# A change to a kernel

A Trainium2 kernel in raw Bass. Each change is traced through the code before it is run; then its result is given, and at the end why.

## The inputs

From the reference program:

~~~python
D_MODEL = 1024
BATCH = 1
SEQ = 256
DEPTH = 2
CTX_LEN = 256
GRID_W = 64
N_EVEN = (DEPTH + 1) // 2
N_ODD = DEPTH // 2
A_GROUPS = 4
A_GROUP_DIM = 128
A_WIDTH = A_GROUPS * A_GROUP_DIM
A_CHUNK = 128
B_HEADS = 4
B_HEAD_DIM = 128
B_WIDTH = B_HEADS * B_HEAD_DIM
B_CONV = 3
GDN_CHUNK = 64
AB_SPLITS = (A_WIDTH, 2 * A_WIDTH, 2 * A_WIDTH + 3 * B_WIDTH, 2 * A_WIDTH + 4 * B_WIDTH,
             2 * A_WIDTH + 4 * B_WIDTH + 2 * B_HEADS)
AB_IN = 2 * A_WIDTH + 4 * B_WIDTH + 4 * B_HEADS
AB_MIX = A_WIDTH + B_WIDTH
C_HEADS = 8
C_NOPE = 128
C_ROPE = 64
C_VDIM = 128
C_Q_LORA = 384
C_KV_LORA = 256
C_IN = C_Q_LORA + C_KV_LORA + C_ROPE
Q_BLOCK = 128
ROPE_THETA = 10000.0
D_FF = 2816
FFN_CONV = 3
EPS = 1e-6
DEPTH_2 = 1
HEAD_DIM = 64
MIX_WIDTH = D_MODEL
N_HEADS_A = (MIX_WIDTH // 2) // HEAD_DIM
N_HEADS_B = (MIX_WIDTH // 2) // HEAD_DIM
D_NOPE = HEAD_DIM
D_ROPE = HEAD_DIM // 2
KV_RANK = 2 * HEAD_DIM
V_DIM = HEAD_DIM
IDX_HEADS = 8
IDX_DIM = HEAD_DIM
TOPK_MAX = 256
def setup_inputs(seed=0):
    out = dict(first_inputs(seed))
    for name, value in second_inputs(seed + 1).items():
        if name != "x":
            out[name + "_2"] = value
    return out
def setup_inputs(seed=0):
    import zlib
    import numpy as np
    out = dict(_drawn_inputs(seed))
    spreads = {}
    factors = {'a_ln_g': 5.429,
     'a_ln_b': 7.828,
     'b_norm_g': 3.759,
     'mla_q_norm_g': 8.0,
     'mla_kv_norm_g': 4.925,
     'kv_norm_g_2': 8.0,
     'norm_cross_g_2': 8.0,
     'norm_mem_g_2': 8.0,
     'norm_mlp_g_2': 9.67,
     'norm_final_g_2': 7.434}
    for name, (base, spread) in spreads.items():
        noise = np.random.default_rng([zlib.crc32(name.encode()), seed]).standard_normal(out[name].shape)
        drawn = base * np.exp(spread * noise) if base else spread * noise
        out[name] = __import__('jax').numpy.asarray(drawn.astype(out[name].dtype))
    for name, factor in factors.items():
        out[name] = (out[name] * factor).astype(out[name].dtype)
    return out
~~~

## The kernel

This version passes the check below. Parts that the changes do not touch are left out, as marked.

~~~python
import math
from contextlib import ExitStack
import concourse.bass as bass
from concourse import mybir
P = 128
D = 1024
KC = D // P
SEQ = 256
T2 = 2 * SEQ
D_FF = 2816
FC = D_FF // P
D_FF_2 = 4096
# ... lines 13 to 44 left out
B0, T0 = {}, {}
_b = _t = 0
for _name, _nb, _nt in STAGES:
    B0[_name], T0[_name] = _b, _t
# ... lines 49 to 56 left out
SUMMED = ("n1_0", "n2_0", "n1_1", "n2_1", "mix", "final1", "cross", "mlp", "final2")
EARLY = KC - 2
# ... lines 59 to 219 left out
def two_blocks_kernel(nc, x_in, mem_in, a_head, a_stream, cond_rows, w_stream, cols, gdn_tables, late_tables, ident, ws_t, bs_row, ln_rows, w_uk, w_uv, out):
# ... lines 221 to 224 left out
    with ctx:
# ... lines 226 to 254 left out
        HH = place("h_high", [P, KC, T2], F32R)
        HL = place("h_low", [P, KC, T2], F32R)
# ... lines 257 to 290 left out
        QKV = place("qkv", [P, 12, T2])
        UV = place("uv", [P, 8, T2])
        GATE = place("gate", [P, 4, T2])
# ... lines 294 to 314 left out
        S = place("state", [P, 2, HEADS, P])
# ... lines 316 to 384 left out
        def wh(n):
            return WH[:, slot(n), :] if slot(n) < 2 else WH2[:, slot(n) - 2, :]
        def wl(n):
            return WL[:, slot(n), :] if slot(n) < 2 else WL2[:, slot(n) - 2, :]
        PL = [ctx.enter_context(nc.psum_tensor(f"proj{i}", [P, 512], F32)) for i in range(2)]
# ... lines 390 to 402 left out
        def sem(name):
            return ctx.enter_context(nc.semaphore(name))
# ... lines 405 to 412 left out
        w_high, w_low, pe_done, tile_out, a_used = map(sem, ("w_high_ready", "w_low_ready", "pe_done", "tile_out", "a_used"))
# ... lines 414 to 422 left out
        G = {n: sem(n) for n in names}
        sc_w, sc_v, sc_s, sc_state, sc_o, sc_out, sc_sd = ([sem(f"{n}{d}") for d in range(2)] for n in (
# ... lines 425 to 445 left out
        LAT = slice(SEQ, T2)
        CTX = slice(0, SEQ)
# ... lines 448 to 501 left out
        def _(pe):
            mm = nc.tensor.matmul
            def mm3(out_, wh, wl, xh, xl, first, last):
                mm(out_, wh, xh, start=first, stop=False)
                mm(out_, wh, xl, start=False, stop=False)
                return mm(out_, wl, xh, start=False, stop=last)
            def weights(n, off=0):
                pe.wait_ge(w_low, n + 1 + off)
            def free_bank(t, off=0):
                pe.wait_ge(tile_out, t + 1 + off)
            def tile(n, t, x, width, off=0):
# ... lines 513 to 517 left out
                last.then_inc(pe_done, 1)
            def first_tiles(name, x, width, ready, order=None):
                n, t = B0[name], T0[name]
                behind = 3 if lead(name) == 2 else 2
                order = order or [(j, k) for step in range(KC + behind) for j, k in ((0, step), (1, step - behind)) if 0 <= k < KC]
                for j, k in order:
                    if k == 0:
                        weights(n + j)
                        free_bank(t + j)
                    if j == 0:
                        pe.wait_ge(*ready(k))
                    w = slice(k * P, (k + 1) * P)
                    last = mm3(PL[(t + j) % 2][:, 0:width], wh(n + j)[:, w], wl(n + j)[:, w], HH[:, k, x], HL[:, k, x], k == 0, k == KC - 1)
                    if k == KC - 1:
                        last.then_inc(pe_done, 1)
            def h_ready(name):
                return lambda k: (n_lo, NORM_S0[name] + k + 1)
            def norm_sum(name, c=0, count=1):
                _, nch, width = NORMS[NORM_I[name]]
                chunks = [0, *range(EARLY, nch)] if name in SUMMED else range(nch)
# ... lines 538 to 595 left out
            def key_products(st, tl):
                tok = slice(st * SEQ + tl * P, st * SEQ + (tl + 1) * P)
# ... lines 598 to 601 left out
            for t in range(GATES, 25):
                tile(t, t, slice(0, T2), T2)
# ... lines 604 to 628 left out
            def values_keys(st, k):
                if k in TURNS[st]:
                    tl = TURNS[st].index(k)
                    pe.wait_ge(G["gb_e"], 8 * st + 8)
                    tok = slice(st * SEQ + tl * P, st * SEQ + (tl + 1) * P)
# ... lines 634 to 636 left out
                    elif st:
                        pe.wait_ge(G["on_n"], 2)
                    for h in range(HEADS):
                        nc.tensor.transpose(PL[0][:, h * P:(h + 1) * P], QKV[:, 8 + h, tok], ID[:])
                    for h in range(HEADS):
                        last = nc.tensor.transpose(PL[1][:, h * P:(h + 1) * P], QKV[:, 4 + h, tok], ID[:])
                    last.then_inc(G["gv_t"], 1)
            def spatial_gate(k):
                if k in (12, 14):
                    for t in (k - 12, k - 11):
# ... lines 647 to 651 left out
                        for g in range(4):
                            last = nc.tensor.transpose(PL[t % 2][:, g * P:(g + 1) * P], UV[:, 4 + g, t * P:(t + 1) * P], ID[:])
                        last.then_inc(G["vt_t"], 1)
            def spatial_products(k):
                if 4 <= k < 8:
# ... lines 657 to 662 left out
                    for g in range(4):
                        o = PL[t % 2][:, g * P:(g + 1) * P]
                        last = mm(o, UV[:, 4 + g, t * P:(t + 1) * P], WS[:, g, :], start=True, stop=True)
# ... lines 666 to 684 left out
            for st in range(2):
# ... lines 686 to 765 left out
                for k in range(2):
# ... lines 767 to 779 left out
                    for d in range(2):
# ... lines 781 to 783 left out
                            pe.wait_ge(sc_v[d], n)
                        if n < 3:
                            for h in range(HEADS):
                                last = mm(bank(2 + d, 4, P)[:, h, :], KD[:, q, h, :], new[:, h, :], start=True, stop=True)
                            last.then_inc(sc_s[d], 1)
                    for d in range(2):
                        q = 2 * chunk_tile(k, d) + d
                        new = VN[:, d, :, :] if n else UU[:, q, :, :]
# ... lines 792 to 801 stand in the diff
                for s in range(4):
                    tile(B0["out0"] + s, T0["out0"] + s, slice(0, T2), T2, 4 * i)
            norm_sum("n2_0")
            def up(layer, x, width):
                name = f"up{layer}"
                first_tiles(name, x, width, h_ready(f"n2_{layer}"))
                for s in (2, 3):
                    tile(B0[name] + s, T0[name] + s, x, width)
# ... lines 810 to 812 left out
            def down(layer, ah, al, width):
                name = f"dn{layer}"
                def one(m, i, per, first):
                    t = T0[name] + m
                    free_bank(t, per * i)
                    for k in range(FC):
                        n, w = B0[name] + 3 * m + k // 8, slice(k % 8 * P, (k % 8 + 1) * P)
                        if k % 8 == 0:
                            weights(n, 3 * per * i)
                        if first:
                            pe.wait_ge(act_lo, FC * layer + k + 1)
                        last = mm3(PL[t % 2][:, 0:width], wh(n)[:, w], wl(n)[:, w], ah[:, k, :], al[:, k, :], k == 0, k == FC - 1)
                        if k % 8 == 7 or k == FC - 1:
                            last.then_inc(pe_done, 1)
# ... lines 827 to 837 left out
            def project(name, x, width, ready=None, loops=2, beside=None):
                if ready:
                    first_tiles(name, x, width, ready)
# ... lines 841 to 848 left out
            up(0, slice(0, T2), T2)
            down(0, AH0, AL0, T2)
            norm_spread("n1_1")
            first_tiles("in1", LAT, SEQ, h_ready("n1_1"))
            for m in range(2, 6):
                x = LAT if m < 3 else slice(0, T2)
# ... lines 855 to 860 left out
            def chunks(name, per, xh, xl, ready, beside=None):
                done = -1
                for m in range(dict((s, n) for s, _, n in STAGES)[name]):
                    t = T0[name] + m
                    free_bank(t)
                    for k in range(per):
                        n, w = B0[name] + (m * per + k) // 8, slice((m * per + k) % 8 * P, ((m * per + k) % 8 + 1) * P)
                        if n != done:
                            weights(n)
# ... lines 870 to 872 left out
                        last = mm3(PL[t % 2][:, 0:xh.shape[2]], wh(n)[:, w], wl(n)[:, w], xh[:, k, :], xl[:, k, :], k == 0, k == per - 1)
                    last.then_inc(pe_done, 1)
                    if beside:
                        beside(m)
            def moving(name, xh, xl, x0, some, toks, per_tile):
                for b in some:
                    n = B0[name] + b
                    weights(n)
                    first, final = b % per_tile == 0, b % per_tile == per_tile - 1
                    for tok in range(toks):
                        t = T0[name] + (b // per_tile) * toks + tok
                        if first:
                            free_bank(t)
                        for kk in range(2):
                            k = 2 * (b % per_tile) + kk
                            x = slice(x0 + tok * P, x0 + (tok + 1) * P)
                            w = slice(kk * 512, (kk + 1) * 512)
                            o = PL[t % 2][:]
                            mm(o, xh[:, k, x], wh(n)[:, w], start=(first and kk == 0), stop=False)
                            mm(o, xh[:, k, x], wl(n)[:, w], start=False, stop=False)
                            last = mm(o, xl[:, k, x], wh(n)[:, w], start=False, stop=(final and kk == 1))
                        last.then_inc(pe_done, 1)
            chunks("uq", 3, CQH, CQL, "cq", lambda m: norm_spread("ckv") if m == 2 else None)
            norm("mem")
            chunks("ukv_k", 2, CKH, CKL, "ckv")
# ... lines 898 to 965 left out
            def mla_scores(a, banks):
                h, qt = a // 4 * 2, a // 2 % 2
                q = slice(qt * P, (qt + 1) * P)
                for i, o in enumerate(banks):
                    mm(o[:], MQ[:, h + i, q], KN[:, h + i, :], start=True, stop=False)
                for i, o in enumerate(banks):
# ... lines 972 to 978 left out
            project("out1", LAT, SEQ, lambda k: (A["at_y"], k // 2 + 1))
            norm("n2_1")
            up(1, LAT, SEQ)
# ... lines 982 to 985 left out
            for c, x in ((10, CTX), (8, LAT)):
# ... lines 987 to 1071 left out
            def out2_products(part):
                n, t = B0["out2"], T0["out2"]
                for i, (j, k) in enumerate(out2_order[part]):
                    if i == 0:
                        weights(n + j)
                        free_bank(t + j)
                        pe.wait_ge(A["at_y"], DSA.e0 + 1 + part)
                    w = slice(k * P, (k + 1) * P)
                    last = mm3(PL[(t + j) % 2][:, 0:SEQ], wh(n + j)[:, w], wl(n + j)[:, w], HH[:, k, LAT], HL[:, k, LAT], k == 4, k == 3)
                    if k == 3:
                        last.then_inc(pe_done, 1)
# ... lines 1083 to 1085 left out
            for s in (2, 3):
                tile(B0["out2"] + s, T0["out2"] + s, LAT, SEQ)
            with pe.Fori(1, 2) as i:
                for s in range(4):
                    tile(B0["out2"] + s, T0["out2"] + s, LAT, SEQ, 4 * i)
            project("xq", CTX, SEQ, h_ready("cross"), beside="cross")
            pe.wait_ge(n_std, NORM_I["cross"] + 1)
            pe.wait_ge(tile_out, T0["xo"] + 2)
            def cross_scores(h, qt, o):
                q = slice(qt * P, (qt + 1) * P)
# ... lines 1096 to 1104 left out
            project("xo", LAT, SEQ, lambda k: (A["at_y"], CRS.e0 + k // 2 + 1))
            project("up2", CTX, SEQ, h_ready("mlp"), 8, beside="mlp")
            norm_spread("mlp")
            def down2(i):
                for m in range(2):
                    t = T0["dn2"] + m
                    free_bank(t, 2 * i)
                    for k in range(32):
                        n, w = B0["dn2"] + 4 * m + k // 8, slice(k % 8 * P, (k % 8 + 1) * P)
                        if k % 8 == 0:
                            weights(n, 8 * i)
                        if m == 0:
                            pe.wait_ge(act_lo, 2 * FC + k + 1)
                        last = mm3(PL[t % 2][:, 0:SEQ], wh(n)[:, w], wl(n)[:, w], AH2[:, k, :], AL2[:, k, :], k == 0, k == 31)
                        if k % 8 == 7:
                            last.then_inc(pe_done, 1)
# ... lines 1121 to 1124 left out
        def _(sp):
# ... lines 1126 to 1136 left out
            def load_cols(g):
                m = slice(2 * g, 2 * g + 2)
                sp.dma_start(A16[:, m, :], a_head[m].rearrange("m p n -> p m n")).then_inc(a_first[g], 16)
            def load_rows(g):
                m = slice(2 * g, 2 * g + 2)
# ... lines 1142 to 1165 left out
            with sp.Fori(0, 3) as i:
                for s in range(4):
                    next_w(B0["out0"] + s, 4 * i)
# ... lines 1169 to 1187 left out
            for k in range(0, KC, 4):
                sp.wait_ge(n_xn, NORM_X0["final2"] + k + 4)
                sp.dma_start(out[:, k:k + 4, :], X[:, k:k + 4, LAT]).then_inc(out_done, 16)
            sp.wait_ge(out_done, 32)
        @block.gpsimd
        def _(pool):
# ... lines 1194 to 1199 left out
            def sum_early(*names):
                for k in range(1, EARLY):
                    for j, name in enumerate(names):
# ... lines 1203 to 1211 left out
            def decayed(st, q):
                tl, z = q // 2, 4 * st + q
                tok = slice(st * SEQ + tl * P, st * SEQ + (tl + 1) * P)
# ... lines 1215 to 1218 left out
                nc.gpsimd.tensor_tensor(q_decayed(st, q), QKV[:, 0:HEADS, tok], ER[:, z % 2, :, :], ALU.mult).then_inc(G["gb_q"], 1)
            for q in range(4):
                decayed(0, q)
            for st in range(2):
# ... lines 1223 to 1225 left out
                for k, (lev, q) in enumerate(LEVELS):
# ... lines 1227 to 1248 left out
                    if st and k in (8, 10, 12, 14):
                        t = k // 2 - 4
                        x = slice(t * P, (t + 1) * P)
                        pool.wait_ge(G["sp_b"], t + 1)
                        nc.gpsimd.tensor_tensor(UV[:, 0:4, x], UV[:, 0:4, x], UV[:, 4:8, x], ALU.mult).then_inc(G["sp_y"], 1)
                    if st == 0 and 24 <= k < 28:
                        t = k - 24
                        x = UV[:, 4:8, t * P:(t + 1) * P]
# ... lines 1257 to 1262 stand in the diff
            sum_early("n1_1")
            pool.wait_ge(tile_out, T0["dn0"] + KC + 2)
            pool.dma_start(LTAB[:], late_tables).then_inc(late_in, 16)
            pool.wait_ge(n_xn, NORM_X0["n1_1"] + 8)
            pool.dma_start(X[:, :, CTX], mem_in).then_inc(mem_ready, 16)
            sum_early("n2_1")
            sum_early("mix", "final1")
            pool.wait_ge(tile_out, T0["dn1"] + KC + 2)
# ... lines 1271 to 1275 left out
            for i in range(4):
                rows = slice(32 * i, 32 * i + 32)
# ... lines 1278 to 1280 left out
        UVF = UV[:].rearrange("p a b -> p (a b)")
        PJF = PJ[:].rearrange("p a b -> p (a b)")
        QCF = QC[:].rearrange("p a b -> p (a b)")
        QKVF = QKV[:].rearrange("p a b -> p (a b)")
# ... lines 1285 to 1287 left out
        def norm_src(name, k):
# ... lines 1289 to 1294 left out
            if name == "mem":
                return X[:, k, CTX]
            return X[:, k, :] if NORMS[NORM_I[name]][2] == T2 else X[:, k, LAT]
        def norm_dst(name, k, low):
            if name in NORM_OUT:
                return NORM_OUT[name][low][:, k, :]
            x = CTX if name in ("mem", *UNSCALED) else LAT if NORMS[NORM_I[name]][2] == SEQ else slice(0, T2)
            return (HL if low else HH)[:, k, x]
        def streams(name):
            return [(CTX, 0), (LAT, 1)] if NORMS[NORM_I[name]][2] == T2 else [(CTX, 1)]
        @block.scalar
        def _(act):
# ... lines 1307 to 1312 left out
            def split(n, off=0):
# ... lines 1314 to 1316 left out
                if n >= 2:
                    act.wait_ge(pe_done, DONE_BLOCK[slot_before(n)] + off)
                f(wh(n), RAW[:, n % 4, :], ACT.Copy).then_inc(w_high, 1)
            def done(t, off=0):
                act.wait_ge(pe_done, DONE_TILE[t] + off)
# ... lines 1322 to 1339 left out
            def norm_high(name, some=None):
# ... lines 1341 to 1343 left out
                for k in some or range(nch):
# ... lines 1345 to 1351 left out
                    else:
                        f(norm_dst(name, k, 0), TMP[:, k, 0:width], ACT.Copy).then_inc(n_hi, 1)
# ... lines 1354 to 1366 left out
            def residuals(name, per, then):
                norm_start("mix" if then == "final1" else then)
                for m in range(KC + 1):
                    if m:
                        if then in UNSCALED:
                            act.wait_ge(tile_out, T0[name] + m + 2)
                            f(norm_dst(then, m - 1, 0), X[:, m - 1, LAT], ACT.Identity, scale=col(then, m - 1)).then_inc(n_hi, 1)
# ... lines 1374 to 1379 left out
            def conv_in(t, k, cv, taps, width, it=0, per=0):
                act.wait_ge(pe_done, DONE_TILE[t] + per * it)
                act.wait_ge(conv_done, cv + k + 1 + per * it)
                n = width // SEQ
                f(XP[:, k % 2, 0:n, 1:SEQ + 1], PL[t % 2][:, 0:width].rearrange("p (s t) -> p s t", s=n), ACT.Copy)
                f(C1[:, k % 2, 0:width], PL[t % 2][:, 0:width], ACT.Identity, scale=C[:, ds(taps + 3 * k + 1 + 3 * per * it, 1)]).then_inc(tile_out, 1)
# ... lines 1386 to 1397 left out
            for g in range(2):
# ... lines 1399 to 1402 left out
                f(MR[0:2, g, :], MROWS[g][0:2, :], ACT.Copy).then_inc(m_rows, 1)
            for j in range(2):
                f(SM[:, j:j + 1], col("one"), ACT.Copy).then_inc(tile_out, 1)
            norm_high("n1_0")
            for t in range(GATES):
# ... lines 1408 to 1410 left out
                f(QKV[:, t, :], C1[:, t % 2, :], ACT.Silu).then_inc(silu_done, 1)
                if t < 8:
                    act.wait_ge(silu_done, t + 1)
                    f(squared(t), QKV[:, t, :], ACT.Square).then_inc(G["l2_sq"], 1)
            act.wait_ge(silu_done, 12)
            def gate_rows():
                done(GATES)
                act.wait_ge(G["g_rows"], 1)
                f(GA[0:8, :], PL[0][0:8, :], ACT.Identity, bias=C[0:8, COL_AT["dt_bias"]:COL_AT["dt_bias"] + 1])
                link(f(GT[32:40, :], PL[0][32:40, :], ACT.Sigmoid))
                f(SM[:, 2:3], col("one"), ACT.Copy).then_inc(tile_out, 1)
# ... lines 1422 to 1432 left out
            for t in range(GATES, 25):
# ... lines 1434 to 1442 left out
                elif t < GATE_AT:
                    done(t)
                    f(UV[:, t - UV_AT, :], PL[t % 2][:], ACT.Gelu).then_inc(tile_out, 1)
                else:
                    done(t)
                    f(GATE[:, t - GATE_AT, :], PL[t % 2][:], ACT.Silu).then_inc(tile_out, 1)
# ... lines 1449 to 1451 left out
            def values(st, k):
                for tl, at in enumerate(TURNS[st]):
                    if k - at in (1, 2):
                        y, d = 2 * st + tl, k - at - 1
                        act.wait_ge(G["gv_t"], y + 1)
                        for h in range(HEADS):
                            last = f(VB[:, 2 * tl + d, h, :], PL[0][:, h * P:(h + 1) * P], ACT.Identity, scale=GTOK[:, y, 32 + 4 * d + h:33 + 4 * d + h])
                        last.then_inc(G["gv_vb"], 1)
            def spatial_gate(k):
                if k in (13, 15):
                    for t in (k - 13, k - 12):
                        act.wait_ge(G["vt_t"], t + 1)
                        f(UV[:, 4:8, t * P:(t + 1) * P], PL[t % 2][:].rearrange("p (a b) -> p a b", a=4), ACT.Copy, accum_out=SM[:, 50 + t:51 + t]).then_inc(G["vt_out"], 1)
                if k in (17, 18):
                    act.wait_ge(G["ln_mean"], 1)
                    for t in (2 * k - 34, 2 * k - 33):
                        if t:
                            act.wait_ge(G["ln_sq"], t)
                        f(STD[:].rearrange("p (a b) -> p a b", a=4), UV[:, 4:8, t * P:(t + 1) * P], ACT.Square, bias=SM[:, 54 + t:55 + t], accum_out=SM[:, 58 + t:59 + t]).then_inc(G["ln_sq"], 1)
# ... lines 1471 to 1473 left out
                if 20 <= k < 24:
                    t = k - 20
                    x = UV[:, 4:8, t * P:(t + 1) * P]
                    act.wait_ge(G["ln_r"], 2)
                    f(x, x, ACT.Identity, scale=SM[:, 58 + t:59 + t], bias=SM[:, 54 + t:55 + t]).then_inc(G["ln_n"], 1)
            def out_squares(st):
                f(ONQ[:], QKV[:, 8:12, st * SEQ:(st + 1) * SEQ], ACT.Square).then_inc(G["on_sq"], 1)
# ... lines 1481 to 1488 left out
            for st in range(2):
                for q in range(4 if st else 0):
                    prelim_exp(1, q)
                for k in range(4, NSTEP):
# ... lines 1493 to 1495 left out
                    x = slice(0, P) if k < NSTEP - 4 else last_half(k % 4)
                    f(M1[x, k % 2, :, :], BK[k % 2][x, 0:4 * 64].rearrange("p (h j) -> p h j", h=HEADS), ACT.Copy).then_inc(G["lv_m1"], 1)
                    if 22 <= k < 26:
# ... lines 1499 to 1502 left out
                        for x in HALVES:
                            last = f(TU[x, q, :, x], TH[x, q, :, :], ACT.Copy)
# ... lines 1505 to 1507 left out
                for q in range(4):
                    act.wait_ge(G["uw_ready"], 4 * st + q + 1)
                    f(UU[:, q, :, :], bank(2 + 2 * (q % 2), 4, P), ACT.Copy).then_inc(G["u_out"], 1)
                n, k = st + 1, 1 - st
                act.wait_ge(G["gb_q"], 4 * st + 4)
                for d in range(2):
                    act.wait_ge(sc_state[d], n)
                    for h in range(HEADS):
                        last = f(SD[:, d, h, :], S[:, d, h, :], ACT.Copy, scale=GE[:, 2 * st + chunk_tile(k, d), d, h:h + 1])
                    last.then_inc(sc_sd[d], 1)
# ... lines 1518 to 1531 stand in the diff
                cv, taps = 12 + 2 * FC * layer, COL_AT["fconv"] + 2 * FC * 3 * layer
                ahf = ah[:].rearrange("p a b -> p (a b)")
                def more(s, i):
                    split(B0[name] + s + lead(name), 4 * i)
                def taps_of(s, i):
                    conv_in(T0[name] + s, s, cv, taps, width, i, 4)
                def silu(p, i):
                    act.wait_ge(conv_done, cv + 2 * p + 3 + 4 * i)
                    f(SG[:, 0:width], C1[:, 0, 0:width], ACT.Silu).then_inc(silu_done, 1)
                def high(p, i):
                    act.wait_ge(act_done, FC * layer + p + 1 + 2 * i)
                    f(ahf[:, ds(p * width + 2 * width * i, width)], A32[:, 0:width], ACT.Copy).then_inc(act_hi, 1)
# ... lines 1544 to 1572 left out
            def copy_to(name, flat, width):
                def evac(s, i):
                    done(T0[name] + s, 4 * i)
                    f(flat[:, ds(s * width + 4 * width * i, width)], PL[(T0[name] + s) % 2][:, 0:width], ACT.Copy).then_inc(tile_out, 1)
# ... lines 1577 to 1580 left out
            for m, o in enumerate([CQ[:, 0, :], CQ[:, 1, :], CQ[:, 2, :], CKV[:, 0, :], CKV[:, 1, :], KR[:]]):
                split(B0["in1"] + m + lead("in1"))
                done(T0["in1"] + m)
                f(o, PL[(T0["in1"] + m) % 2][:, 0:o.shape[1]], ACT.Copy).then_inc(tile_out, 1)
# ... lines 1585 to 1596 left out
            def walk(name, place_of, beside=None):
                nb, nt = next((b, t) for s, b, t in STAGES if s == name)
                events = [(DONE_BLOCK[B0[name] + b], 0, b) for b in range(nb)] + [(DONE_TILE[T0[name] + t], 1, t) for t in range(nt)]
                for _, is_tile, j in sorted(events):
                    if is_tile:
                        o = place_of(j)
                        done(T0[name] + j)
                        f(o, PL[(T0[name] + j) % 2][:, 0:o.shape[1]], ACT.Copy).then_inc(tile_out, 1)
# ... lines 1605 to 1619 left out
            def attend(ly, out_bank, out_chunks):
                for a in range(ly.steps):
                    w = ly.kt * P
                    if 2 <= a < ly.n + 2:
# ... lines 1624 to 1627 left out
                        f(PT[:, p % 2, 0:ly.kt, :], BK[2 + p % 2][:, 0:w].rearrange("p (k q) -> p k q", k=ly.kt), ACT.Copy).then_inc(A["at_pt"], 1)
# ... lines 1629 to 1634 left out
                    if a >= ly.lag and (a - ly.lag) % ly.per == 0:
                        e = (a - ly.lag) // ly.per
                        act.wait_ge(A["at_o"], ly.a0 + ly.per * (e + 1))
                        f(out_chunks(HH, e), out_bank(e), ACT.Copy).then_inc(A["at_hi"], 1)
            def pair_step(ly, a, out_bank, out_chunk):
                if 2 <= a < ly.n + 2:
# ... lines 1641 to 1644 left out
                    f(PT[:, p % 2, 0:2 * nk, :], BK[2 + p % 2][:, 0:2 * nk * P].rearrange("p (k q) -> p k q", k=2 * nk), ACT.Copy).then_inc(A["at_pt"], 1)
# ... lines 1646 to 1652 left out
                if ly is DSA and a >= 5 and a % 2 == 1 and (a - 5) // 2 < 4:
# ... lines 1654 to 1657 left out
                    f(OL[:, e % 2, :, :], BK[4 + e % 2][:, 0:T2].rearrange("p (i q) -> p i q", i=2), ACT.Copy).then_inc(A["ol_out"], 1)
                if a >= ly.lag and (a - ly.lag) % ly.per == 0:
# ... lines 1660 to 1664 left out
                    f(out_chunk(HH, e), out_bank(e), ACT.Copy).then_inc(A["at_hi"], 1)
            attend(MLA, lambda e: BK[4 + e % 2][:, 0:512].rearrange("p (c q) -> p c q", c=2), lambda h, e: h[:, 2 * e:2 * e + 2, LAT])
# ... lines 1667 to 1676 left out
            for m in range(22):
                split(B0["in2"] + m + lead("in2"))
                done(T0["in2"] + m)
                f(PJ[:, m, :], PL[(T0["in2"] + m) % 2][:, 0:SEQ], ACT.Copy).then_inc(tile_out, 1)
# ... lines 1681 to 1689 left out
            for b in range(4):
# ... lines 1691 to 1693 left out
                if b == 3:
                    for m in range(2):
                        t = T0["in2_v"] + m
                        done(t)
                        f(VBK[:, m, :], PL[t % 2][:], ACT.Copy).then_inc(tile_out, 1)
                    act.wait_ge(A["ct_t"], 1)
                    f(CTK[:], BK[5][:, 0:SEQ].rearrange("p (k c) -> p k c", k=2), ACT.Copy).then_inc(A["ct_out"], 1)
                index_relu(b)
            for j in range(SIDE):
                if j < 8:
                    split(B0["xk"] + j + lead("xk"))
                    done(T0["xk"] + j)
                    f(KCR[:, j, :], PL[(T0["xk"] + j) % 2][:, 0:SEQ], ACT.Copy).then_inc(tile_out, 1)
                else:
                    split(B0["xv"] + j - 8 + lead("xv"))
                    if j % 4 == 3:
                        for m in (2 * (j // 12), 2 * (j // 12) + 1):
                            t = T0["xv"] + m
                            done(t)
                            f(VC[:, m % 2, m // 2 * 512:(m // 2 + 1) * 512], PL[t % 2][:], ACT.Copy).then_inc(tile_out, 1)
                index_relu(4 + j)
                if j < 4:
                    for h in (2 * j, 2 * j + 1):
                        act.wait_ge(A["ql_m"], h + 1)
                        f(QL[:, h, :], latent_bank(h)[:, 0:SEQ], ACT.Copy).then_inc(A["ql_out"], 1)
                if j >= DIL_AT:
                    pair_step(DIL, j - DIL_AT, lambda e: BK[4 + e][:].rearrange("p (c q) -> p c q", c=2), lambda h, e: h[:, 4 + 2 * e:6 + 2 * e, LAT])
# ... lines 1721 to 1723 left out
            for s in range(8):
                split(B0["xq"] + s + lead("xq"))
                done(T0["xq"] + s)
                f(QC[:, s, :], PL[(T0["xq"] + s) % 2][:, 0:SEQ], ACT.Copy).then_inc(tile_out, 1)
# ... lines 1728 to 1732 left out
            def up2_tile(s, i):
# ... lines 1734 to 1737 left out
                f(C1[:, s % 2, 0:SEQ], PL[t % 2][:, 0:SEQ], ACT.Relu).then_inc(tile_out, 1)
# ... lines 1739 to 1749 left out
        def _(dve):
# ... lines 1751 to 1756 left out
            def low(n, off=0):
# ... lines 1758 to 1760 left out
                v.tensor_tensor(wl(n), RAW[:, n % 4, :], wh(n), ALU.subtract).then_inc(w_low, 1)
# ... lines 1762 to 1805 left out
            def two_norms():
# ... lines 1807 to 1818 left out
                for k in range(KC + 1):
                    if k < KC:
                        v.scalar_tensor_tensor(TMP[:, k, CTX], X[:, k, LAT], gain[:, k:k + 1], BK[0][:, CTX], ALU.mult, ALU.mult).then_inc(n_xn, 1)
                    if k:
                        dve.wait_ge(n_hi, NORM_S0["mix"] + k)
                        v.tensor_tensor(norm_dst("mix", k - 1, 1), TMP[:, k - 1, CTX], norm_dst("mix", k - 1, 0), ALU.subtract).then_inc(n_lo, 1)
# ... lines 1825 to 1831 left out
            def add(name, m, gate, width, it=0, per=0):
                t = T0[name] + m
                blocks = DONE_TILE[T0[name] + 1] - DONE_TILE[T0[name]]
                dve.wait_ge(pe_done, DONE_TILE[t] + blocks * per * it)
                for x, s in ([(CTX, 0), (LAT, 1)] if width == T2 else [(LAT, 1)]):
                    o = XF[:, ds(m * T2 + x.start + per * T2 * it, SEQ)]
                    y = PL[t % 2][:, x if width == T2 else CTX]
# ... lines 1839 to 1846 left out
            for m in range(A_FIRST - A_COLS):
# ... lines 1848 to 1850 left out
                for s, o in enumerate((PROD0[:], w)):
# ... lines 1852 to 1866 left out
            def mod_tile(j, cond, products, off=0):
                dve.wait_ge(a_landed[j % 2], 16 * (j // 2 + 1) + 8 * off)
                w = AR[:, j % 2, :]
                for s, o in enumerate((products[:], w)):
# ... lines 1871 to 1880 left out
            def decays(st, q):
# ... lines 1882 to 1885 left out
                for h in range(HEADS):
                    last = v.scalar_tensor_tensor(DT[:, z % 2, h, :], rows_banks(st, q)[0][:, h * P:(h + 1) * P], CP[:, 2 * st + tl, d, h:h + 1], gtab("neg", d), ALU.subtract, ALU.add)
# ... lines 1888 to 1902 left out
            for t in range(GATES, 24):
# ... lines 1904 to 1922 left out
                if t == 16:
# ... lines 1924 to 1931 left out
                    link(v.tensor_tensor(CP[:], cum, by_k, ALU.subtract))
                    v.tensor_tensor(BE, cum, by_k, ALU.add)
                    v.tensor_tensor(EK, total, CP[:], ALU.subtract)
                    v.tensor_copy(GE, total)
                    v.tensor_tensor(BR, by_k, by_q, ALU.subtract).then_inc(G["g_cum"], 1)
# ... lines 1937 to 1943 left out
            def keys(st, k):
                for tl, at in enumerate(TURNS[st]):
                    if k - at in (1, 2):
                        y = 2 * st + tl
                        dve.wait_ge(G["gv_t"], y + 1)
                        for d in range(2):
                            o, factor = ((KBG, BE), (KD, EK))[k - at - 1]
                            last = v.tensor_tensor(o[:, 2 * tl + d, :, :], PL[1][:].rearrange("p (a b) -> p a b", a=HEADS),
                                                   factor[:, y, d, :].unsqueeze(2).to_broadcast([P, HEADS, P]), ALU.mult)
                        last.then_inc(G["gv_k"], 1)
            def spatial_gate(k):
# ... lines 1955 to 1963 left out
                if 20 <= k < 24:
                    t = k - 20
                    x = UV[:, 4:8, t * P:(t + 1) * P]
                    dve.wait_ge(G["ln_n"], t + 1)
                    v.tensor_tensor(x, x, LNR[:, 0, :, :], ALU.mult).then_inc(G["ln_g"], 1)
            def spatial_products(k):
                if 4 <= k < 8:
                    t = k - 4
                    dve.wait_ge(G["sp_s"], t + 1)
                    v.tensor_tensor(UV[:, 4:8, t * P:(t + 1) * P], PL[t % 2][:].rearrange("p (a b) -> p a b", a=4),
                                    BS[:].rearrange("p (a b) -> p a b", a=4), ALU.add).then_inc(G["sp_b"], 1)
            def out_factor(st):
                dve.wait_ge(G["on_root"], st + 1)
                v.reciprocal(SM[:, 64:72], SM[:, 64:72]).then_inc(G["on_std"], 1)
            def out_norm(st):
                x = slice(st * SEQ, (st + 1) * SEQ)
                dve.wait_ge(G["on_bc"], st + 1)
# ... lines 1981 to 1988 stand in the diff
                if k == 14:
                    out_norm(0)
            for st in range(2):
                eye = gtab("eye", 0, 64).unsqueeze(1).to_broadcast([P, HEADS, 64])
                def halves_of(i):
                    return BK[i][:, 0:4 * 64].rearrange("p (h j) -> p h j", h=HEADS)
                def first_u(q):
                    dve.wait_ge(G["lv_ct"], (NSTEP - 4) * st + q + 1)
                    v.tensor_tensor(TH[:, q, :, :], eye, CT[:, q % 2, :, :], ALU.subtract).then_inc(G["lv_u"], 1)
# ... lines 1998 to 2009 left out
                for k, (lev, q) in enumerate(LEVELS):
                    b = k % 2
                    if lev == 0:
# ... lines 2013 to 2015 left out
                        v.tensor_tensor(TT[:, q, :, :], eye, halves_of(b), ALU.subtract).then_inc(G["lv_tu"], 1)
                    else:
                        dve.wait_ge(G["lv_x"], (NSTEP - 4) * st + k - 3)
                        new = halves_of(3 + 2 * b)
                        if lev < NLEV - 1:
                            v.tensor_tensor(TT[:, q, :, :], TT[:, q, :, :], halves_of(2 + 2 * b), ALU.subtract)
                            last = v.tensor_tensor(TH[:, q, :, :], TH[:, q, :, :], new, ALU.subtract)
# ... lines 2023 to 2041 left out
                for k in range(2):
                    n = 2 * st + k
                    if n:
                        for d in range(2):
                            q = 2 * chunk_tile(k, d) + d
                            dve.wait_ge(sc_w[d], n)
                            v.tensor_tensor(VN[:, d, :, :], UU[:, q, :, :], bank(d, 4, P), ALU.subtract).then_inc(sc_v[d], 1)
                    for d in range(2 if n < 3 else 0):
                        dve.wait_ge(sc_s[d], n + 1)
                        if n:
                            dve.wait_ge(sc_sd[d], n)
                            ins = v.tensor_tensor(S[:, d, :, :], SD[:, d, :, :], bank(2 + d, 4, P), ALU.add)
                        else:
                            ins = v.tensor_copy(S[:, d, :, :], bank(2 + d, 4, P))
                        ins.then_inc(sc_state[d], 1)
                    for d in range(2):
                        c = 2 * st + chunk_tile(k, d)
                        dve.wait_ge(sc_o[d], n + 1)
                        o = QKV[:, 8:12, c * P:(c + 1) * P]
# ... lines 2061 to 2075 stand in the diff
                        if width:
                            add(name, s, gate, width, i, 4)
                        low(B0[name] + s + lead(name), 4 * i)
            def up(layer, ah, al, width):
                name = f"up{layer}"
                cv, taps = 12 + 2 * FC * layer, COL_AT["fconv"] + 2 * FC * 3 * layer
                ahf, alf = ah[:].rearrange("p a b -> p (a b)"), al[:].rearrange("p a b -> p (a b)")
                def more(s, i):
# ... lines 2084 to 2090 left out
                def low_part(p, i):
                    dve.wait_ge(act_hi, FC * layer + p + 1 + 2 * i)
                    o = ds(p * width + 2 * width * i, width)
                    v.tensor_tensor(alf[:, o], A32[:, 0:width], ahf[:, o], ALU.subtract).then_inc(act_lo, 1)
# ... lines 2095 to 2148 left out
            project("out0", T2, 2)
# ... lines 2150 to 2176 left out
            def attend(ly, out_bank, out_chunks):
                for a in range(ly.steps):
# ... lines 2179 to 2193 left out
                    if a >= ly.lag and (a - ly.lag) % ly.per == 0:
                        e = (a - ly.lag) // ly.per
                        dve.wait_ge(A["at_hi"], ly.e0 + e + 1)
                        v.tensor_tensor(out_chunks(HL, e), out_bank(e), out_chunks(HH, e), ALU.subtract).then_inc(A["at_y"], 1)
            def pair_step(ly, a, out_bank, out_chunk, mask):
# ... lines 2199 to 2212 left out
                if a >= ly.lag and (a - ly.lag) % ly.per == 0:
                    e = (a - ly.lag) // ly.per
                    dve.wait_ge(A["at_hi"], ly.e0 + e + 1)
                    v.tensor_tensor(out_chunk(HL, e), out_bank(e), out_chunk(HH, e), ALU.subtract).then_inc(A["at_y"], 1)
            attend(MLA, lambda e: BK[4 + e % 2][:, 0:512].rearrange("p (c q) -> p c q", c=2), lambda h, e: h[:, 2 * e:2 * e + 2, LAT])
# ... lines 2218 to 2224 left out
            for m in range(22):
# ... lines 2226 to 2229 left out
                for k in range(4 * (m - 20), 4 * (m - 20) + 4):
                    x = X[:, k, LAT]
                    v.scalar_tensor_tensor(x, x, col("final1", k), BK[0][:, LAT], ALU.mult, ALU.mult).then_inc(n_xn, 1)
# ... lines 2233 to 2277 left out
            def unscaled(name, then):
                for m in range(KC + 1):
# ... lines 2280 to 2282 left out
                    if m:
                        dve.wait_ge(n_hi, NORM_S0[then] + m)
                        v.scalar_tensor_tensor(norm_dst(then, m - 1, 1), X[:, m - 1, LAT], col(then, m - 1), norm_dst(then, m - 1, 0), ALU.mult, ALU.subtract).then_inc(n_lo, 1)
# ... lines 2286 to 2296 left out
            def up2_tile(s, i):
# ... lines 2298 to 2304 left out
                v.tensor_tensor(alf[:, o], square, ahf[:, o], ALU.subtract).then_inc(act_lo, 1)
# ... lines 2306 to 2315 left out
            v.tensor_copy(TMP[:, 5, CTX], BK[0][:, CTX]).then_inc(dn_scaled, 1)
            def add_scaled(m, i=0):
                t = T0["dn2"] + m
                dve.wait_ge(pe_done, DONE_TILE[t] + 8 * i)
                dve.wait_ge(dn_scaled, m + 1 + 2 * i)
                v.tensor_tensor(TMP[:, 6, CTX], PL[t % 2][:, CTX], TMP[:, 5, CTX], ALU.mult).then_inc(dn_scaled, 1)
                dve.wait_ge(dn_scaled, m + 2 + 2 * i)
                o = XF[:, ds(m * T2 + SEQ + 2 * T2 * i, SEQ)]
                v.tensor_tensor(o, o, TMP[:, 6, CTX], ALU.add).then_inc(tile_out, 1)
# ... lines 2325 to 2346 left out
~~~

## The check

Each version is built for the chip and then run in the instruction-level simulator with its race detector on. The run must end, and the outputs must be finite and agree with the reference within bounds. A version can fail by a data race, a semaphore race, a deadlock, NaN or inf, wrong values, a read of memory that it has not written, or a refusal by the build. The simulator fills memory that was never written with NaN and refuses most reads of bytes that still belong to an earlier tile.

## Change 1, to the kernel above

~~~diff
--- before.py
+++ after.py
@@ -792,10 +792,32 @@
                         for h in range(HEADS):
                             last = mm(bank(4 + d, 4, P)[:, h, :], new[:, h, :], ATT[:, q, h, :], start=(n == 0 and h == 0), stop=(h == HEADS - 1))
                         last.then_inc(sc_o[d], 1)
+            def out_part(j, chunks, x, final=None):
+                n, t = B0["out0"] + j, T0["out0"] + j
+                for k in chunks:
+                    w = slice(k * P, (k + 1) * P)
+                    last = mm3(PL[t % 2][:, x], wh(n)[:, w], wl(n)[:, w], HH[:, k, x], HL[:, k, x], k == 0, k == final)
+                return last
+            both = slice(0, T2)
+            weights(B0["out0"])
+            free_bank(T0["out0"])
+            pe.wait_ge(G["y_a"], 4)
+            out_part(0, range(4), both)
             out_sums(1)
+            weights(B0["out0"] + 1)
+            free_bank(T0["out0"] + 1)
+            out_part(1, range(2), both)
             out_spread(1)
-            first_tiles("out0", slice(0, T2), T2, lambda k: (G["y_a"], 4) if k < 4 else (G["y_b"], 2),
-                        [(j, k) for ks in (range(4), range(4, KC)) for j in range(2) for k in ks])
+            out_part(1, range(2, 4), both)
+            pe.wait_ge(G["y_b"], 1)
+            for j in range(2):
+                out_part(j, range(4, KC), CTX)
+            pe.wait_ge(G["y_b"], 2)
+            for j in range(2):
+                out_part(j, range(4, 6), LAT)
+            pe.wait_ge(G["y_b"], 3)
+            for j in range(2):
+                out_part(j, range(6, KC), LAT, KC - 1).then_inc(pe_done, 1)
             for s in (2, 3):
                 tile(B0["out0"] + s, T0["out0"] + s, slice(0, T2), T2)
             with pe.Fori(1, 2) as i:
@@ -1257,6 +1279,12 @@
                         pool.wait_ge(ws_in, 48)
                         pool.wait_ge(G["ln_g"], t + 1)
                         nc.gpsimd.tensor_tensor(x, x, LNR[:, 1, :, :], ALU.add).then_inc(G["ln_v"], 1)
+            for d in range(2):
+                pool.wait_ge(sc_s[d], 3)
+            for t in range(4):
+                tok = slice(t * P, (t + 1) * P)
+                pool.wait_ge(G["sp_hi"], t + 1)
+                nc.gpsimd.tensor_tensor(HL[:, 0:4, tok], UV[:, 0:4, tok], HH[:, 0:4, tok], ALU.subtract).then_inc(G["y_a"], 1)
             sum_early("n2_0")
             pool.wait_ge(n_lo, NORM_S0["n2_0"] + KC)
             pool.dma_start(CB1[:], cond_rows).then_inc(rows_in[1], 16)
@@ -1518,14 +1546,15 @@
             for t in range(4):
                 act.wait_ge(G["sp_y"], t + 1)
                 f(HH[:, 0:4, t * P:(t + 1) * P], UV[:, 0:4, t * P:(t + 1) * P], ACT.Copy).then_inc(G["sp_hi"], 1)
-            act.wait_ge(G["on_y"], 1)
+            act.wait_ge(G["on_y"], 2)
             f(HH[:, 4:8, CTX], QKV[:, 8:12, CTX], ACT.Copy).then_inc(G["on_hi"], 1)
             for d in range(2):
                 act.wait_ge(sc_out[d], 4)
             out_squares(1)
             out_root(1)
-            act.wait_ge(G["on_y"], 2)
-            f(HH[:, 4:8, LAT], QKV[:, 8:12, LAT], ACT.Copy).then_inc(G["on_hi"], 1)
+            for p in range(2):
+                act.wait_ge(G["on_y"], 3 + p)
+                f(HH[:, 4 + 2 * p:6 + 2 * p, LAT], QKV[:, 8 + 2 * p:10 + 2 * p, LAT], ACT.Copy).then_inc(G["on_hi"], 1)
             residuals("out0", 1, "n2_0")
             def up(layer, ah, width):
                 name = f"up{layer}"
@@ -1981,8 +2010,10 @@
                 for p in range(2):
                     o = QKV[:, 8 + 2 * p:10 + 2 * p, x]
                     v.scalar_tensor_tensor(o, o, col("b_norm"), OUT_BANKS[st][p][:].rearrange("p (a b) -> p a b", a=2), ALU.mult, ALU.mult).then_inc(G["on_n"], 1)
-                dve.wait_ge(G["on_n"], 2 * st + 2)
-                v.tensor_tensor(QKV[:, 8:12, x], QKV[:, 8:12, x], GATE[:, :, x], ALU.mult).then_inc(G["on_y"], 1)
+                for p in range(2):
+                    o = QKV[:, 8 + 2 * p:10 + 2 * p, x]
+                    dve.wait_ge(G["on_n"], 2 * st + p + 1)
+                    v.tensor_tensor(o, o, GATE[:, 2 * p:2 * p + 2, x], ALU.mult).then_inc(G["on_y"], 1)
             def first_outputs(k):
                 if k == 12:
                     out_factor(0)
@@ -2061,15 +2092,13 @@
                         new = bank(4 + d, 4, P)
                         ins = v.tensor_copy(o, new) if k == 0 else v.tensor_tensor(o, o, new, ALU.add)
                         ins.then_inc(sc_out[d], 1)
+            dve.wait_ge(G["on_hi"], 1)
+            v.tensor_tensor(HL[:, 4:8, CTX], QKV[:, 8:12, CTX], HH[:, 4:8, CTX], ALU.subtract).then_inc(G["y_b"], 1)
             out_factor(1)
-            for t in range(4):
-                tok = slice(t * P, (t + 1) * P)
-                dve.wait_ge(G["sp_hi"], t + 1)
-                v.tensor_tensor(HL[:, 0:4, tok], UV[:, 0:4, tok], HH[:, 0:4, tok], ALU.subtract).then_inc(G["y_a"], 1)
             out_norm(1)
-            for st, x in enumerate((CTX, LAT)):
-                dve.wait_ge(G["on_hi"], st + 1)
-                v.tensor_tensor(HL[:, 4:8, x], QKV[:, 8:12, x], HH[:, 4:8, x], ALU.subtract).then_inc(G["y_b"], 1)
+            for p in range(2):
+                dve.wait_ge(G["on_hi"], 2 + p)
+                v.tensor_tensor(HL[:, 4 + 2 * p:6 + 2 * p, LAT], QKV[:, 8 + 2 * p:10 + 2 * p, LAT], HH[:, 4 + 2 * p:6 + 2 * p, LAT], ALU.subtract).then_inc(G["y_b"], 1)
             def project(name, width=None, gate=None, loops=2):
                 with dve.Fori(0, loops) as i:
                     for s in range(4):
~~~

### Trace

1. The diff, hunk by hunk.
 - PE: `first_tiles("out0", ...)` becomes `out_part`. It writes `PL[t % 2]` from `HH`, `HL` and blocks `B0["out0"]`, +1. It waits on `w_low`, `tile_out`, `y_a` 4 and `y_b` 1, 2, 3, and increments `pe_done` twice. Pieces run before `out_sums(1)` and around `out_spread(1)`.
 - Pool: waits `sc_s[d]` 3 and `sp_hi`, writes `HL[:, 0:4, tok]`, and increments `y_a` four times.
 - ACT: the CTX copy waits `on_y` 2. The LAT copy is two halves, waiting `on_y` 3 and 4; `on_hi` now ends at 3.
 - DVE `out_norm`: the gate product is two halves, waiting `on_n` 2st+1 and 2st+2, with two `on_y` per stream.
 - DVE tail: the CTX low part moves ahead of `out_factor(1)`. The `y_a` loop is removed and the LAT low part is halved; `y_b` ends at 3.

2. Coverage of the sums.
 - For j=0, chunks 0-3 run over 512 columns, then 4-7 on CTX, then 4-5 and 6-7 on LAT.
 - For j=1, chunks 0-1, 2-3 run over 512 columns, then the same tail.
 - Each column half gets all eight chunks once, with `w = slice(k * P, (k + 1) * P)` and matching tokens.

3. Are the accumulation flags right? `k == 0` occurs once per bank, on the full 512-column product. Its three matmuls start the group, and every later piece adds.
 - The CTX columns never get stop, because `final=None` makes `k == final` false. The Trainium skill's PSUM page says `last_mm` behaves like flag 0 and has no observable effect, so the sum is unchanged.
 - The kernel's own attention output also reads heads 0-2, which have `stop=(h == HEADS - 1)` false. The read of CTX columns is therefore an existing form, and the value follows from the start flag and written bits.

4. Could another group start inside these banks while they are open? `out_spread(1)` writes `OUT_BANKS[1]`, whose definition is left out.
 - In the old code PE wrote chunks 0-3 of both tiles into both `PL` banks after only `y_a` 4. DVE raised that before `out_norm(1)` read `OUT_BANKS[1]`.
 - If those banks were `PL`, the passing version would have overwritten them unordered. So `OUT_BANKS[1]` lies outside `PL`.
 - The bank of `out_sums(1)` is different. The old `y_a` followed `out_factor(1)`, so its read was ordered whichever bank it was. Its lines are left out, so this remains a residual risk.

5. Earlier readers of `PL`, since `y_a` no longer comes from DVE.
 - Spatial products: DVE reads them before `sp_b`, then come `sp_y`, `sp_hi` and `y_a`. This chain holds.
 - `values` on ACT reads `PL[0]` in the level loop. `sp_hi` comes later on ACT's strict FIFO queue, and Pool waits for it.
 - `keys` on DVE reads `PL[1]` in the st=1 loop. PE's `pe.wait_ge(sc_v[d], n)` at n=3 needs a DVE instruction issued later on a strict FIFO, so that read has finished.
 - Projection tiles are covered by both `free_bank` calls.

6. Are block 0 and block 1 ready without a cycle? DVE's `project` and ACT's `residuals` start at `s + lead(name)`-style offsets with a lead of at least 2. Blocks 0 and 1 must therefore be split earlier, and no split is printed between the scan and those calls on either queue. `weights(B0["out0"] + 1)` before `out_spread(1)` waits for nothing that needs the spread.

7. Deadlock walk.
 - PE waits `y_a` 4. Pool needs `sc_s` 3 for each d, which PE raised at n=0, 1, 2, and `sp_hi` 1..4.
 - ACT raises `sp_hi` after its st loop. That loop waits at most `sc_state` 2, and needs none of the out0 products.
 - PE then runs `out_sums(1)`. ACT reaches `out_root(1)` after `on_y` 2 and `sc_out` 4.
 - `on_y` is 2 after `out_norm(0)`, called at k=14 of the levels. `sc_out` 4 comes from the scan tail, which PE has fed with `sc_o` 4.
 - DVE waits `on_hi` 1, which ACT raises before its `sc_out` wait, then does `y_b` 1 and `out_factor(1)`. The chain ends at `out_spread(1)`.

8. Count of the split semaphores.
 - `out_norm(0)`: `on_n` 1, 2, then `on_y` 1, 2. `out_norm(1)`: `on_n` 3, 4, then `on_y` 3, 4.
 - ACT's LAT halves wait 3 and 4, copying `QKV` 8:10 into `HH` 4:6 and 10:12 into 6:8.
 - DVE waits `on_hi` 2 and 3 and raises `y_b` 2 and 3.
 - PE uses chunks 4-5 after 2 and 6-7 after 3. Each semaphore has one incrementing engine.
 - The printed `pe.wait_ge(G["on_n"], 2)` keeps its meaning, because `on_n` totals did not move.

9. Does PE see the high parts? Its `y_a` wait covers Pool's four writes. Each followed `sp_hi`, so ACT's `HH[:, 0:4]` is ordered too. `y_b` carries `on_hi` the same way.

10. The removed DVE order. Pool's `HL[:, 0:4]` formerly came after all of DVE's scan work and `out_factor(1)`. `place` may overlay buffers.
 - `HL[:, 0:4]` is 4 × 512 × 4 = 8192 bytes per partition. `KD`, indexed by four q, four heads and P, has that size too, at 4-byte elements.
 - If they coincide, `sc_s[d]` at 3 follows the last `KD` product, since `if n < 3` stops them at n=2. The offsets are left out.
 - An overlay with `ATT`, `VN` or `UU` would be unguarded, because `sc_o` 4 is not waited. No printed line shows such an overlay.

11. `HL[:, 4:8, CTX]` is written earlier by DVE. It follows `sc_o[d]` 4 for both d, so PE's scan reads are finished. `ONQ` is the other buffer now live beside it; its place is left out.

12. Pool operand rules. All three operands are SBUF, so PSUM is not involved. Pool's own `UV` multiply precedes through `sp_y`, ACT and `sp_hi`, so the two Pool instructions are ordered. An fp32 subtract giving an F32R result is the same arithmetic as on DVE. Pool already writes matmul operands such as `q_decayed`, though their dtype is left out.

13. `pe_done` rises for j=0, then j=1, each on a final LAT product. MATMULs complete in order, so all CTX columns have landed. Block reads end there as well, so a slot is not freed early. Later writers of `HH`, `HL` or `UV` wait on out0's `pe_done`, which follows `y_a` 4 and so covers Pool's accesses.

14. Weighing. No printed fault remains. The riskiest access is Pool's write to `HL[:, 0:4]`, guarded by `pool.wait_ge(sc_s[d], 3)`. After it come the hidden bank of `out_sums(1)` and the place of `ONQ`. The first of these would surface as a race. The expectation is that the version passes.

Verdict before the run: it passes the check (chance of passing: 80 in 100).

### Result

The version passed the check. It also gave the right result on a Trainium2 chip.

## Why change 1 passed

A near version failed with a data race:

~~~text
RaceCondition: Single-core race (core 0)
WRITE(h_low_64) without proper synchronization with prior op READ(k_decay_112) which is PE instruction #2065, but this WRITE is only synchronized with PE instructions through #2048.
Prior Instruction I-2616 :  PE Matmult wait:S[scan_v0]>=2 out=[dt.float32@bank2_set:[[512, 128], [1, 128]]] in=[dt.float32@v_new_83_set:[[1024, 128], [1, 128]], dt.float32@k_decay_112_set:[[2048, 128], [1, 128]]] start_tensor_calc=True stop_tensor_calc=True tile_size=(128, 128) tile_position=(0, 0) 
[cut]
~~~

From that version to this one:

~~~diff
--- before.py
+++ after.py
@@ -793,9 +793,9 @@
                             last = mm(bank(4 + d, 4, P)[:, h, :], new[:, h, :], ATT[:, q, h, :], start=(n == 0 and h == 0), stop=(h == HEADS - 1))
                         last.then_inc(sc_o[d], 1)
-            def out_part(j, chunks, x):
+            def out_part(j, chunks, x, final=None):
                 n, t = B0["out0"] + j, T0["out0"] + j
                 for k in chunks:
                     w = slice(k * P, (k + 1) * P)
-                    last = mm3(PL[t % 2][:, x], wh(n)[:, w], wl(n)[:, w], HH[:, k, x], HL[:, k, x], k == 0, k == KC - 1)
+                    last = mm3(PL[t % 2][:, x], wh(n)[:, w], wl(n)[:, w], HH[:, k, x], HL[:, k, x], k == 0, k == final)
                 return last
             both = slice(0, T2)
@@ -818,5 +818,5 @@
             pe.wait_ge(G["y_b"], 3)
             for j in range(2):
-                out_part(j, range(6, KC), LAT).then_inc(pe_done, 1)
+                out_part(j, range(6, KC), LAT, KC - 1).then_inc(pe_done, 1)
             for s in (2, 3):
                 tile(B0["out0"] + s, T0["out0"] + s, slice(0, T2), T2)
@@ -1280,4 +1280,6 @@
                         pool.wait_ge(G["ln_g"], t + 1)
                         nc.gpsimd.tensor_tensor(x, x, LNR[:, 1, :, :], ALU.add).then_inc(G["ln_v"], 1)
+            for d in range(2):
+                pool.wait_ge(sc_s[d], 3)
             for t in range(4):
                 tok = slice(t * P, (t + 1) * P)
~~~

The risky move is the low part of chunks 0-3, which goes from DVE to Pool. The near version's race shows that `h_low` shares bytes with `k_decay`, which the scan's state products read. On DVE the write came after `dve.wait_ge(sc_s[d], n + 1)` had run at n=2, so PE's products into the state for both d were known finished.

Pool has no such history. `pool.wait_ge(G["sp_hi"], t + 1)` brings in ACT, whose last printed scan wait before those copies is `sc_state[d]` at 2. That reaches only the n=1 state update, hence `sc_s` 2. The near version relied on this alone. Its message names a PE Matmult waiting `S[scan_v0]>=2`, which is the d=0, n=2 product reading `k_decay`. The `h_low` write was synchronized with PE only through #2048, short of #2065.

The passing version adds `pool.wait_ge(sc_s[d], 3)` for both d. `if n < 3` makes n=2 the last such product, and its increment is the third, so every `KD` read has finished before Pool writes.

The deciding rule comes from the message and the code: a write by one engine into bytes that another engine reads needs a wait covering that engine's last read of them. The near version also placed `stop` differently. No run isolates that edit; the Trainium skill's PSUM page gives `last_mm` no observable effect on hardware, which does not settle what the simulator makes of it.

The trace in hindsight. The forecast was right. Step 10 decided it: it matched `HL[:, 0:4]` and `KD` at 8192 bytes each (4 × 512 × 4, and 4 × 4 × 128 × 4, agreeing with the message's step of 2048 float32 elements), then tied `sc_s[d]` at 3 to the last `KD` product. Step 4 on the `out_sums(1)` bank, step 6 on `lead`, and steps 10 and 11 on buffer placement rested on left-out lines. The pass settles that the checker found no conflict there, and the near message confirms the overlay that step 10 held as a condition.

To carry over. When a write moves to another engine, list the waits the old engine had already passed and check that the new engine has one covering the last reader of any buffer sharing those bytes. Here the third `sc_s` increment for each d was waited for again on Pool.
